# A change to a kernel

A Trainium2 kernel in raw Bass. Each change is traced through the code before it is run; then its result is given, and at the end why.

## The inputs

From the reference program:

~~~python
D_MODEL = 1024
BATCH = 1
SEQ = 512
DEPTH = 1
N_META = 16
CHUNK = 64
N_PAD = CHUNK - N_META
GLA_HEADS = 4
GLA_DK = 128
GLA_DV = 256
GLA_KEY = GLA_HEADS * GLA_DK
GLA_VAL = GLA_HEADS * GLA_DV
GATE_RANK = 16
GATE_TAU = 16.0
SSM_WIDTH = D_MODEL
SSM_GROUP = 16
SSM_GROUPS = SSM_WIDTH // SSM_GROUP
SSM_STATE = 64
D_FF = 4 * D_MODEL
EPS = 1e-6
Q_END = GLA_KEY
K_END = Q_END + GLA_KEY
V_END = K_END + GLA_VAL
R_END = V_END + GLA_VAL
A_END = R_END + GATE_RANK
U_END = A_END + SSM_WIDTH
G1_END = U_END + D_MODEL
IN_WIDTH = G1_END + D_MODEL
N_HEADS = 8
QK_NOPE_DIM = 64
QK_ROPE_DIM = 32
V_HEAD_DIM = 64
Q_LORA_RANK = 384
KV_LORA_RANK = 256
ROPE_BASE = 10000.0
Q_BLOCK = 128
QK_DIM = QK_NOPE_DIM + QK_ROPE_DIM
ATTN_WIDTH = N_HEADS * V_HEAD_DIM
CONV_CHANNELS = 512
CONV_KERNEL = 31
N_GROUPS = 4
EXPERTS_PER_GROUP = 8
TOP_K_IN_GROUP = 2
D_EXPERT = 128
IN_COLS = Q_LORA_RANK + KV_LORA_RANK + QK_ROPE_DIM + 2 * CONV_CHANNELS + 2 * D_MODEL
def setup_inputs(seed=0):
    out = dict(first_inputs(seed))
    for name, value in second_inputs(seed + 1).items():
        if name != "x":
            out[name + "_2"] = value
    return out
def setup_inputs(seed=0):
    import zlib
    import numpy as np
    out = dict(_drawn_inputs(seed))
    spreads = {}
    factors = {'a_re': 8.0,
     'b_re': 3.301,
     'b_im': 3.365,
     'c_re': 3.314,
     'c_im': 3.359,
     'b_glu': 4.515,
     'ada_b_2': 5.447,
     'norm1_g_2': 8.0,
     'norm2_g_2': 8.0,
     'q_norm_g_2': 8.0,
     'w_uq_2': 4.716,
     'kv_norm_g_2': 8.0,
     'conv_b_2': 8.0,
     'conv_ln_g_2': 8.0,
     'conv_ln_b_2': 8.0,
     'router_group_b_2': 8.0,
     'router_expert_b_2': 8.0,
     'final_norm_g_2': 2.754}
    for name, (base, spread) in spreads.items():
        noise = np.random.default_rng([zlib.crc32(name.encode()), seed]).standard_normal(out[name].shape)
        drawn = base * np.exp(spread * noise) if base else spread * noise
        out[name] = __import__('jax').numpy.asarray(drawn.astype(out[name].dtype))
    for name, factor in factors.items():
        out[name] = (out[name] * factor).astype(out[name].dtype)
    return out
~~~

## The kernel

This version passes the check below. Parts that the changes do not touch are left out, as marked.

~~~python
from contextlib import ExitStack
import math
import numpy as np
import concourse.bass as bass
from concourse import mybir
F32 = mybir.dt.float32
I32 = mybir.dt.int32
U32 = mybir.dt.uint32
F32R = mybir.dt.float32r
BF16 = mybir.dt.bfloat16
ALU = mybir.AluOpType
ACT = mybir.ActivationFunctionType
AX = mybir.AxisListType.X
EPS = 1e-6
NT = 528
RING = 3
MAGIC = 12582912.0
C1, C2, C3 = 6.28125, 0.0019350051879882812, 3.0199159819e-07
PI_IN = 3.1415925
BIG = -3.0e38
VEC = [("g_mix_pre", 8), ("b_gate", 4), ("gla_norm_g", 8), ("d_skip", 8), ("b_glu", 16), ("g_mix_post", 8),
       ("g_ffn_pre", 8), ("g_ffn_post", 8), ("c_2", 8), ("ada_b_2", 48), ("norm1_g_2", 8), ("norm2_g_2", 8),
# ... lines 23 to 28 left out
NVEC = _o
CST = [("ident", 128), ("ones", 128), ("tril", 128), ("reset", NT), ("freq", 1), ("sign", 1), ("eps", 1), ("rev4", 4), ("rev8", 8)]
# ... lines 31 to 34 left out
NCST = _o
PLAN = ([("k", i) for i in range(2)] + [("v", i) for i in range(4)] + [("q", i) for i in range(2)]
# ... lines 37 to 51 left out
NU = len(PLAN)
WHOLE = ("ada",)
NB = 7
COLS = [("ex", i) for i in range(8)] + [("dn", i) for i in range(4)]
STREAM = []
# ... lines 57 to 62 left out
ROW = 1024 + 8
MC = 128 + 2 * 12 + NB
def program(nc, W, wmoe, mcst, vecs, cst, xT, wal, wgu, bc, rw, posr, posc, xslot, yslot, out):
    ctx = ExitStack()
    with ctx:
        def sbt(name, shape, dt=F32):
            return ctx.enter_context(nc.sbuf_tensor(name, shape, dt))
        def semaphore(name):
            return ctx.enter_context(nc.semaphore(name))
        ENG = ["pe", "act", "dve", "pool", "sp"]
        sem = {e: semaphore("s_" + e) for e in ENG}
        s_ring = [semaphore(f"s_ring{i}") for i in range(RING)]
        s_gat = [semaphore(f"s_gat{i}") for i in range(RING + 3)]
        s_xs = [semaphore(f"s_xs{i}") for i in range(2)]
        s_back = [semaphore(f"s_back{i}") for i in range(4)]
        s_clear, s_scat, s_y, s_out = [semaphore("s_" + n) for n in ("clear", "scat", "y", "out")]
        queue = {e: [] for e in ENG}
        count = {e: 0 for e in ENG}
        def flat(w):
            if w is None:
                return []
            if isinstance(w, tuple):
                return [w]
            return [t for x in w for t in flat(x)]
        def emit(e, fn, w=None, inc=True):
            queue[e].append((flat(w), fn, inc))
            if inc:
                count[e] += 1
            return (sem[e], count[e])
        def now(e):
            return (sem[e], count[e])
        def step(e, fn, w=None):
            return emit(e, fn, [now(e), flat(w)])
        def act(o, i, f, w=None, **kw):
            return step("act", lambda g: g.activation(o, i, f, **kw), w)
        def tt(o, a, b, op, w=None, e="dve"):
            return step(e, lambda g: g.tensor_tensor(o, a, b, op), w)
        def ts(o, a, s1, s2, op0, op1=None, w=None, e="dve"):
            if op1 is None:
                return step(e, lambda g: g.tensor_scalar(o, a, s1, None, op0), w)
            return step(e, lambda g: g.tensor_scalar(o, a, s1, s2, op0, op1), w)
        def stt(o, a, s, b, op0, op1, w=None):
            return step("dve", lambda g: g.scalar_tensor_tensor(out=o, in0=a, scalar=s, in1=b, op0=op0, op1=op1), w)
        def cp(o, i, w=None, e="dve"):
            if e == "act":
                return act(o, i, ACT.Copy, w)
            return step(e, lambda g: g.tensor_copy(o, i), w)
        def red(o, i, op, w=None):
            return step("dve", lambda g: g.tensor_reduce(o, i, AX, op), w)
        def recip(o, i, w=None):
            return step("dve", lambda g: g.reciprocal(o, i), w)
        def zero(o, w=None, e="pool"):
            return step(e, lambda g: g.memset(o, 0.0), w)
        MUL, ADD, SUB, MAX = ALU.mult, ALU.add, ALU.subtract, ALU.max
        def mm(group, w=None):
            for n, (o, l, r, st, sp, *own) in enumerate(group):
                t = emit("pe", lambda g, o=o, l=l, r=r, st=st, sp=sp: g.matmul(
                    o, l, r, start=st, stop=sp, skip_group_check=True), [flat(w) if n == 0 else [], flat(own)],
                    n == len(group) - 1)
            return t
        def mm3(o, ls, rs, first=True, last=True, w=None):
            n = len(ls)
            out = []
            for k, ((lh, ll), (rh, rl)) in enumerate(zip(ls, rs)):
                out += [(o, lh, rh, first and k == 0, False, w[k] if w else None), (o, lh, rl, False, False),
                        (o, ll, rh, False, last and k == n - 1)]
            return out
        def tr(group, w=None):
            w = flat(w)
            for n, (o, i, idt) in enumerate(group):
                t = emit("pe", lambda g, o=o, i=i, idt=idt: g.transpose(o, i, idt), w if n == 0 else None,
                         n == len(group) - 1)
            return t
        banks = [ctx.enter_context(nc.psum_tensor(f"bank{i}", [128, 512], F32)) for i in range(8)]
        bfree = [None] * 8
        bnext = [0]
        def take():
            i = next(j % 8 for j in range(bnext[0], bnext[0] + 8) if bfree[j % 8] != "held")
            bnext[0] = i + 1
            f, bfree[i] = bfree[i], "held"
            return i, banks[i][:, :], f
        def give(i, t):
            bfree[i] = flat(t)
# ... lines 146 to 152 left out
        def load_unit(n, w):
            s = n % RING
            emit("sp", lambda g: g.dma_start(ringt[:, s, :], W[n]).then_inc(s_ring[s], 16), w, False)
        def landed(n):
            return (s_ring[n % RING], 16 * (n // RING + 1))
        ring_read = [None] * RING
        def release(n, t):
            ring_read[n % RING] = t
            if n + RING < NU:
                load_unit(n + RING, t)
        def split_unit(n):
            z = nsplit[0] % 2
            nsplit[0] += 1
            r = ringt[:, n % RING, :]
            t = act(wst[:, z, 0, :], r, ACT.Copy, [landed(n), wfree[z]])
            t = tt(wst[:, z, 1, :], r, wst[:, z, 0, :].bitcast(F32), SUB, t, low[0])
            release(n, t)
            ready[n] = (z, t)
# ... lines 171 to 185 left out
        def used(z, t):
            wfree[z] = t
# ... lines 188 to 192 left out
        ARENA = (nc.sbuf_top - base) // 32 * 8
        names = [0]
        def place(at, n, dt):
            names[0] += 1
            return nc.alloc_sbuf_tensor_at(f"a{names[0]}", [128, n], dt, offset=base + 4 * at)[:, :]
        spans = []
        def barrier():
            return [now(e) for e in ("pe", "act", "dve", "pool")]
        freed = []
        def al(*dims, dt=F32, by=("act", "dve", "pool"), top=False):
            size = int(np.prod(dims))
            n = (size + 7) // 8 * 8
# ... lines 205 to 230 left out
        def high_low(a):
            o, n, _ = where[id(a)]
            return place(o, int(np.prod(a.shape[1:])), F32R).rearrange("p (a b) -> p a b", b=a.shape[2])
        def drop(*aps, w=None):
            t = flat([barrier(), flat(w)])
            for a in aps:
                o, n, _ = where.pop(id(a))
                spans.remove((o, n))
                freed.append((o, n, t))
        def vec(name):
            o, n = VOFF[name]
            return vt[:, o:o + n]
        def con(name):
            o, n = COFF[name]
            return ct[:, o:o + n]
        n_ld = [0]
        def ld(o, i, w=None):
            s = semaphore(f"s_ld{n_ld[0]}")
            n_ld[0] += 1
            emit("sp", lambda g: g.dma_start(o, i).then_inc(s, 16), w, False)
            return (s, 16)
# ... lines 252 to 254 left out
        HT = al(8, NT)
# ... lines 256 to 262 left out
        def split(pair, src, w=None, e="dve"):
            t = act(pair[0], src, ACT.Copy, w)
            return tt(pair[1], src, pair[0].bitcast(F32), SUB, t, e)
        def sum_squares(acc, src, tmp, first, w=None):
            if first:
                return act(acc, src, ACT.Square, w)
            t = act(tmp, src, ACT.Square, [flat(w), now("dve")])
            return tt(acc, acc, tmp, ADD, t)
        def over_partitions(acc, rstd, t, dim):
            i, b, f = take()
            b = b[:, 0:acc.shape[1]]
            tm = mm([(b, ones, acc, True, True)], [t, t_c, f])
            return root(i, b, rstd, tm, dim)
        def root(i, b, rstd, tm, dim):
            t = act(rstd, b, ACT.Sqrt, [tm, t_c, now("dve")], scale=1.0 / dim, bias=con("eps"))
            give(i, t)
            return recip(rstd, rstd, t)
        def split_all(n, value, high, lower, eng=("dve", "pool")):
            t, out = [], []
            for k in range(n + 1):
                if k < n:
                    t.append(high(k, value(k)))
                if k:
                    out.append(lower(k - 1, t[k - 1], eng[(k - 1) % len(eng)]))
            return out
        def halves_of(h, l, src):
            return (lambda k, t: act(h[:, k, :], src[:, k, :], ACT.Copy, t),
                    lambda k, t, e: tt(l[:, k, :], src[:, k, :], h[:, k, :].bitcast(F32), SUB, t, e))
        def rms(src, n, acc, tmp, rstd, w, dim):
            for k in range(n):
                t = sum_squares(acc, src[:, k, :], tmp[:, k % 2, :], k == 0, w)
            return over_partitions(acc, rstd, t, dim)
# ... lines 295 to 312 left out
        def pairs(h, l, lo=0, hi=512, n=8):
            return [(h[:, k, lo:hi], l[:, k, lo:hi]) for k in range(n)]
# ... lines 315 to 339 left out
        def reduce_angle(r, th, n, w=None):
            ts(n, th, 1.0 / (2 * math.pi), MAGIC, MUL, ADD, w)
            ts(n, n, -MAGIC, None, ADD)
            stt(r, n, -C1, th, MUL, ADD)
            stt(r, n, -C2, r, MUL, ADD)
            stt(r, n, -C3, r, MUL, ADD)
            return ts(r, r, PI_IN, -PI_IN, ALU.min, MAX)
        def sin_cos(s, c, r, w):
            act(s, r, ACT.Sin, w)
            t = act(c, r, ACT.Abs)
            t = ts(c, c, -1.0, math.pi / 2, MUL, ADD, t)
            return act(c, c, ACT.Sin, t)
        K = al(4, NT)
        LA = al(4, NT)
        PW = al(9, 2, 32)
        NPW = al(9, 32)
# ... lines 356 to 359 left out
        def ssm_parameters():
# ... lines 361 to 371 left out
            for s in range(1, 8):
# ... lines 373 to 378 left out
                tt(PW[:, s + 1, 1, :], q1, q2, ADD)
            ts(NPW, PW[:, :, 0, :], -1.0, None, MUL)
            ts(L8i[:, 0, :], PW[:, 8, 1, :], -1.0, None, MUL)
            cp(L8i[:, 1, :], PW[:, 8, 1, :])
            ts(zr, lr, -1.0, None, ADD)
            tt(q1, ar, ar, MUL)
            tt(q2, ai, ai, MUL)
# ... lines 386 to 395 left out
        def to_k(j, b, t, lo, hi):
            return cp(K[:, j, lo:hi], b, t, "act")
# ... lines 398 to 407 left out
        def log_gate():
            for h in range(4):
                for lo, hi in ((0, 264), (264, NT)):
# ... lines 411 to 413 left out
                    tb = act(e1[:, h, lo:hi], b, ACT.Abs, tm, bias=bg[:, h:h + 1])
                    give(i, ts(LA[:, h, lo:hi], b, bg[:, h:h + 1], 0.0, ADD, ALU.min, tb))
            for h in range(4):
                act(e1[:, h, :], e1[:, h, :], ACT.Exp, scale=-1.0)
# ... lines 418 to 421 left out
        Q = al(4, 512)
        VV = al(4, 1024)
        VM = al(1024)
# ... lines 425 to 444 left out
        U = al(8, NT)
        O = al(8, 512)
        ex = al(3, NT)
        QK = al(4, 512)
        dc = al(2, 9)
        S = al(8, 256)
        SC = al(2, 512)
# ... lines 452 to 459 left out
        def chunks(a):
            return a.rearrange("p (c t) -> p c t", t=64)
# ... lines 462 to 482 left out
        def to_u(j, b, t, lo, hi):
            return cp(U[:, j, lo:hi], b, t, "act")
        t_oh = {}
        def head_norm(h):
            z = h % 2
            i, b, f = take()
            t = mm([(b, ones, QK[:, 2 * z + dv, :], dv == 0, dv == 1) for dv in range(2)], [pe_h[("s", h)], f])
            t = root(i, b, QK[:, 2 * z + 1, :], [t, now("pe")], 256)
            for dv in range(2):
                j = 2 * h + dv
                t_oh[h] = stt(O[:, j, :], O[:, j, :], vec("gla_norm_g")[:, j:j + 1], QK[:, 2 * z + 1, :], MUL, MUL, t)
            pe_h[h] = t_oh[h]
        rt = [LA[:, k, 0:512] for k in range(4)]
        def gate_r(j, b, t):
            z = j % 2
            act(rt[2 * z], b, ACT.Sigmoid, [t, rfree[z]])
            ta = cp(rt[2 * z + 1], b, None, "act")
            tt(rt[2 * z], rt[2 * z], rt[2 * z + 1], MUL, ta, "pool")
            rfree[z] = tt(O[:, j, :], O[:, j, :], rt[2 * z], MUL, t_oh[j // 2], "pool")
            return ta
        gla_prepare(0)
# ... lines 504 to 577 left out
        BC = al(4, 512, by=("sp",))
        t_bc = ld(BC, bc)
        tkeep = al(2, 512)
        G = [al(4, 8, 32) for _ in range(2)]
        D = [[al(2, 9, 32, top=True) for _ in range(2)] for _ in range(2)]
        Pt = al(2, 288)
        KT = al(8, 128, top=True)
# ... lines 585 to 588 left out
        def b16(a):
            return a.unsqueeze(2).to_broadcast([128, 32, 16])
# ... lines 591 to 598 left out
        def weights_in(cb, w):
            pw = [PW[:, 7::-1, k, 4 * cb:4 * cb + 4].rearrange("p j g -> p g j").unsqueeze(3).to_broadcast([128, 4, 8, 16])
                  for k in range(2)]
            bb = [x[:, 4 * cb:4 * cb + 4, :].unsqueeze(2).to_broadcast([128, 4, 8, 16]) for x in (br, bi_)]
            t1, t2 = [tw[:, k, :].rearrange("p (g j h) -> p g j h", g=4, j=8) for k in range(2)]
            for k, (x, y, op) in enumerate(((0, 1, SUB), (1, 0, ADD))):
                tt(t1, pw[0], bb[x], MUL)
                tt(t2, pw[1], bb[y], MUL)
                for hf in range(2):
                    p = slice(64 * hf, 64 * hf + 64)
                    t = tt(G[k][p, :, :, 16 * hf:16 * hf + 16], t1[p], t2[p], op, [t_z, w])
            return t
        def weights_out(hb, d, w, e):
            def powers(a):
                return a[:, :, 2 * hb:2 * hb + 2].rearrange("p j g -> p g j").unsqueeze(3).to_broadcast([128, 2, 9, 16])
            pr, pi, npr = powers(PW[:, :, 0, :]), powers(PW[:, :, 1, :]), powers(NPW)
            c_r, c_i = [x[:, 2 * hb:2 * hb + 2, :].unsqueeze(2).to_broadcast([128, 2, 9, 16]) for x in (cr, ci)]
            tmp = Pt if e == "pool" else tw
            t1, t2 = [tmp[:, k, 0:288].rearrange("p (g j h) -> p g j h", g=2, j=9) for k in range(2)]
            for k, (x, cx, cy) in enumerate(((pr, c_r, c_i), (npr, c_i, c_r))):
# ... lines 619 to 624 left out
        after = {"g": None, "d": None, "s": None, "y": None}
        t_d = [weights_out(0, D[0], None, "dve"), weights_out(1, D[1], None, "pool")]
        t_g = weights_in(0, None)
        head_norm(3)
        drop(QK, P32)
        SX = al(67, 2, 32)
        GT = [al(4, 128) for _ in range(4)]
        US = [al(132) for _ in range(4)]
        for cb in range(8):
# ... lines 634 to 661 left out
            if cb < 7:
                t_d = [weights_out(2 * cb + 2 + k, D[k], after["d"], "pool") for k in range(2)]
                t_g = weights_in(cb + 1, after["g"])
            b0, s0, f0 = take()
# ... lines 666 to 680 left out
        SZ = al(8, 512, by=("act",))
# ... lines 682 to 689 left out
        dread = [after["d"], after["d"], None, None]
        td0 = [weights_out(hb, D[hb], dread[hb], "pool") for hb in range(2)]
        low[0] = "pool"
        for i in range(2, 4):
            linear("r", i, gate_r, xr, t_xn)
        t_o = now("pool")
        for i in range(4):
            linear("zg", i, lambda j, b, t: act(SZ[:, j, :], b, ACT.Sigmoid, t), xr, t_xn)
        drop(LA)
        t_zg = now("act")
        for _ in range(2):
            D.append([al(2, 9, 32, by=("pool", "dve")) for _ in range(2)])
            for a in D[-1]:
                t_z = zero(a)
        gt = al(2, 512, by=("act", "dve"))
        def gelu(j):
            y, x = U[:, j, 16:NT], gt[:, j % 2, :]
            t = act(x, y, ACT.Square, now("dve"))
            ts(x, x, 0.044715, 1.0, MUL, ADD, t)
            t = tt(x, x, y, MUL)
            t = act(x, x, ACT.Sigmoid, t, scale=2 * math.sqrt(2 / math.pi))
            tt(y, x, y, MUL, t)
        def out_weights(cb):
            return [weights_out(hb, D[hb % 4], dread[hb % 4], "dve" if hb % 2 else "pool") for hb in (2 * cb, 2 * cb + 1)]
        td = td0
        for cb in range(8):
# ... lines 716 to 738 left out
        MX = SZ
# ... lines 740 to 750 left out
        def e_z(j, b, t):
            held[j] = act(sg[j % 2], b, ACT.Sigmoid, [t, free[j % 2]])
            return held[j]
        def e_a(j, b, t):
            free[j % 2] = stt(sg[2 + j % 2], b, bgl[:, j:j + 1], sg[j % 2], ADD, MUL, [t, held[j]])
            return free[j % 2]
        def e_b(j, b, t):
            ta = act(sg[4 + j % 2], b, ACT.Sigmoid, [t, now("dve")], bias=bgl[:, 8 + j:9 + j])
            tt(sg[2 + j % 2], sg[2 + j % 2], sg[4 + j % 2], MUL, ta)
            t = tt(MX[:, j, :], MX[:, j, :], sg[2 + j % 2], ADD)
            t_mx.append(split((mh[:, j, :], ml[:, j, :]), MX[:, j, :], t))
            return ta
# ... lines 763 to 767 left out
        XR = al(8, 512, by=("sp",))
        t_xr = [ld(XR[:, 4 * i:4 * i + 4, :], xT[:, 4 * i:4 * i + 4, 16:NT]) for i in range(2)]
        X = XR
        nrm = al(4, 512, by=("act", "dve"))
        rs = nrm[:, 3, :]
        def out_block(Z, j, b, t):
            t = cp(Z[:, j, :], b, t, "act")
            sum_squares(nrm[:, 2, :], Z[:, j, :], nrm[:, j % 2, :], j == 0)
            return t
        def add_norm(Z, g, w):
            t = over_partitions(nrm[:, 2, :], rs, [now("dve"), now("act")], 1024)
            i, b, f = take()
            tp = []
            for k in range(8):
                t1 = stt(Z[:, k, :], Z[:, k, :], g[:, k:k + 1], rs, MUL, MUL, [t, w])
                t2 = tt(X[:, k, :], X[:, k, :], Z[:, k, :], ADD, t1, "pool" if k % 2 else "dve")
                ta = act(nrm[:, k % 3, :], X[:, k, :], ACT.Square, [t2, tp[k - 3] if k > 2 else now("pe")])
                tp.append(mm([(b, ones, nrm[:, k % 3, :], k == 0, k == 7)], [ta, f]))
            return root(i, b, rs, tp[7], 1024)
        Z = al(8, 512, by=("act", "dve"))
# ... lines 788 to 796 left out
        adab = al(2048, by=("dve",))
        ft = nrm
        cact = small[:, 0:8]
        ta = act(cact, vec("c_2"), ACT.Sigmoid)
        t_ca = tt(cact, cact, vec("c_2"), MUL, ta)
        ffree = [None] * 2
        pe_f = [None]
        def relu2(j, b, t):
            z = j % 2
            r, q = ft[:, 2 * z, :], ft[:, 2 * z + 1, :]
            k = j % 16
            ta = act(r, b, ACT.Relu, [t, ffree[z], pe_f[0]])
            tb = act(fh[:, k, :], r, ACT.Square)
            tt(q, r, r, MUL, ta)
            ffree[z] = tt(fl[:, k, :], q, fh[:, k, :].bitcast(F32), SUB, tb)
            return ta
        def ada_unit():
            i = PLAN[upos[0]][1]
            n, u, tu = unit("ada", i)
            q, k = i // 8, i % 8
            if k == 0:
                t = ts(adab, u, cact[:, 0:1], None, MUL, None, [tu, t_ca, now("pe") if q else None])
            else:
                t = stt(adab, u, cact[:, k:k + 1], adab, MUL, ADD, tu)
            release(n, t)
            if k == 7:
                bi, b, f = take()
                tm = mm([(b[:, j:j + 1], adab[:, 128 * j:128 * j + 128], ones[:, 0:1], True, True) for j in range(16)], [t, f])
                give(bi, tt(adat[:, 16 * q:16 * q + 16], b[:, 0:16], vec("ada_b_2")[:, 16 * q:16 * q + 16], ADD, tm))
        for hf in range(2):
            for i in range(16):
                if i < 8:
                    linear("f1", 8 * hf + i, relu2, pairs(hh, hl), t_hn)
                    if i == 7:
                        t_h1 = [now("act"), now("dve")]
                else:
                    c, kg = (i - 8) // 2, (i - 8) % 2
                    z, u, tu = unit("f2", 8 * hf + i - 8)
                    u = u.rearrange("p a (k m) -> p a k m", k=8)
                    if kg == 0:
                        pair = [take() for _ in range(2)]
                    for j, (bi, b, f) in enumerate(pair):
                        ls = [(u[:, 0, k, 128 * j:128 * j + 128], u[:, 1, k, 128 * j:128 * j + 128]) for k in range(8)]
                        t = mm(mm3(b, ls, pairs(fh[:, 8 * kg:8 * kg + 8], fl[:, 8 * kg:8 * kg + 8]), kg == 0, kg == 1),
                               [tu, t_h1, f])
                        if kg == 1:
                            o = Z[:, 2 * c + j, :]
                            if hf == 0:
                                give(bi, cp(o, b, [t, t_hn], "act"))
                            else:
                                t2 = tt(o, o, b, ADD, [t, now("act")])
                                give(bi, t2)
                                jj = 2 * c + j
                                sum_squares(nrm[:, 2, :], o, nrm[:, jj % 2, :], jj == 0, t2)
                    used(z, t)
                    pe_f[0] = t
                if PLAN[upos[0]][0] == "ada":
                    ada_unit()
        drop(hh, hl, fh, fl, adab)
        t_rs = add_norm(Z, vec("g_ffn_post"), None)
        drop(Z)
        ada = [adat[:, 8 * k:8 * k + 8] for k in range(6)]
        g1, g2 = small[:, 8:16], small[:, 56:64]
        for gs, gn, sc in ((g1, "norm1_g_2", ada[1]), (g2, "norm2_g_2", ada[4])):
            ts(gs, sc, 1.0, None, ADD)
            tt(gs, gs, vec(gn), MUL)
        def modulate(tmp, k, gs, t):
            return stt(tmp, X[:, k, :], gs[:, k:k + 1], rs, MUL, MUL, t)
        hh, hl = al(8, 512, dt=F32R, by=("act",)), al(8, 512, dt=F32R, by=("dve",))
        mt = al(8, 512, by=("dve",))
        t_hb = split_all(
            8, lambda k: modulate(mt[:, k, :], k, g1, t_rs),
            lambda k, t: act(hh[:, k, :], mt[:, k, :], ACT.Identity, t, bias=ada[0][:, k:k + 1]),
            lambda k, t, e: stt(hl[:, k, :], mt[:, k, :], ada[0][:, k:k + 1], hh[:, k, :].bitcast(F32), ADD, SUB, t))
        drop(mt)
        hb = pairs(hh, hl)
        LAT = al(5, 512, by=("act",), top=True)
        KP = al(2, 512, by=("dve",))
        TR = al(3, 512, by=("dve", "act"))
        CU = al(4, 542, by=("act", "pool"))
        CA = al(4, 512, by=("act", "dve"))
        kpe = al(512, by=("dve",))
        pos_f = al(516, by=("dve",), top=True)
        pint = al(516, by=("sp",), top=True)
        MKf = al(1024, by=("dve",))
        MK = MKf.bitcast(BF16).rearrange("p (m k) -> p m k", m=4)
        t_z = zero(CU[:, :, 0:30])
        pi32 = pint.bitcast(I32)
        t_pos = [ld(pi32[:, 0:512], posr), ld(pi32[:, 512:516], posc)]
        cp(pos_f, pi32, t_pos)
        PR = TR[:, 2, :]
        ts(PR, pos_f[:, 0:512], con("freq"), None, MUL)
        t = reduce_angle(PR, PR, TR[:, 0, :])
        t = sin_cos(TR[:, 1, :], TR[:, 0, :], PR, t)
        t_tr = ts(TR[:, 1, :], TR[:, 1, :], con("sign"), None, MUL, None, t)
        for m in range(4):
            t_mk = ts(MK[:, m, :], pos_f[:, 0:512], pos_f[:, 512 + m:513 + m], BIG, ALU.is_gt, MUL)
        drop(pos_f, pint)
        def rope(o, b, w):
            tt(KP[64:96, 0, :], b[64:96, :], TR[64:96, 0, :], MUL, [w, t_tr])
            t = tt(KP[64:96, 1, :], b[96:128, :], TR[96:128, 1, :], MUL)
            tt(o, KP[64:96, 0, :], KP[64:96, 1, :], ADD)
            return t
        def e_lat(j, b, t):
            if j < 5:
                return cp(LAT[:, j, :], b, t, "act")
            return rope(kpe[64:96, :], b, t)
        low[0] = "pool"
        def e_cin(j, b, t):
            if j < 4:
                return cp(CA[:, j, :], b, t, "act")
            o = CU[:, j - 4, 30:542]
            t = act(o, b, ACT.Sigmoid, [t, t_z])
            tt(o, o, CA[:, j - 4, :], MUL, t)
            return t
        cw = vec("conv_w_2").rearrange("p (c k) -> p c k", k=31)
        CO = CA
        def convolve(c):
            for k in range(31):
                i = CU[:, c, k:k + 512]
                if k == 0:
                    t = ts(CO[:, c, :], i, cw[:, c, 0:1], vec("conv_b_2")[:, c:c + 1], MUL, ADD)
                else:
                    t = stt(CO[:, c, :], i, cw[:, c, k:k + 1], CO[:, c, :], MUL, ADD)
            return t
        for i in range(4):
            linear("cin", i, e_cin, hb, t_hb)
            if i == 2:
                convolve(0)
        convolve(1)
        for i in range(3):
            linear("lat", i, e_lat, hb, t_hb)
        t_kpe0 = now("dve")
        t_lat0 = now("act")
        acc = al(2, 512, by=("act",))
        t_sq = []
        for lo, n in ((0, 3), (3, 2)):
            for k in range(n):
                t = sum_squares(acc[:, lo // 3, :], LAT[:, lo + k, :], nrm[:, k % 2, :], k == 0, t_lat0)
            t_sq.append(t)
        GA = al(8, 512, by=("act",))
        def gates_a(i):
            linear("ga", i, lambda j, b, t: act(GA[:, j, :], b, ACT.Sigmoid, t), hb, t_hb)
        gates_a(0)
        lat = {lo: (al(n, 512, dt=F32R, by=("act",)), al(n, 512, dt=F32R, by=("dve",))) for lo, n in ((3, 2), (0, 3))}
        for lo, n, name, dim in ((0, 3, "q_norm_g_2", 384), (3, 2, "kv_norm_g_2", 256)):
            t = over_partitions(acc[:, lo // 3, :], rs, t_sq[lo // 3], dim)
            gates_a(1 + lo // 3)
            for k in range(n):
                t = stt(LAT[:, lo + k, :], LAT[:, lo + k, :], vec(name)[:, k:k + 1], rs, MUL, MUL, t)
                t_lat = split((lat[lo][0][:, k, :], lat[lo][1][:, k, :]), LAT[:, lo + k, :], t)
        drop(LAT, acc)
        for c in range(2, 4):
            t_co = convolve(c)
        gates_a(3)
        GC = al(8, 512, by=("act",))
        for i in range(4):
            linear("gc", i, lambda j, b, t: act(GC[:, j, :], b, ACT.Sigmoid, t), hb, t_hb)
        t_ga = now("act")
        low[0] = "dve"
        drop(hh, hl, CU)
        QH = al(8, 512, by=("act", "dve"))
        KH = al(8, 512, by=("act", "pool"))
        V2 = al(4, 512, by=("act",))
        cp(KH[64:96, :, :], kpe[64:96, :].unsqueeze(1).to_broadcast([32, 8, 512]), t_kpe0, "pool")
        t_kpe = now("pool")
        def e_q(h, b, t):
            ta = cp(QH[0:64, h, :], b[0:64, :], t, "act")
            return [ta, rope(QH[64:96, h, :], b, t)]
        for i in range(2):
            linear("uq", i, e_q, pairs(*lat[0], n=3), t_lat, 3, 1536)
        t_rope = now("dve")
        zkv, u, tu = unit("kv", 0)
        u = u.rearrange("p a (k m) -> p a k m", k=2)
        kvp = pairs(*lat[3], n=2)
        for h in range(8):
            i, b, f = take()
            ls = [(u[:, 0, k, 64 * h:64 * h + 64], u[:, 1, k, 64 * h:64 * h + 64]) for k in range(2)]
            t = mm(mm3(b[0:64, :], ls, kvp), [tu, t_lat, f])
            give(i, cp(KH[0:64, h, :], b[0:64, :], t, "act"))
        t_qk = [now("act"), t_rope, t_kpe]
        drop(KP, TR, kpe, *lat[0])
        QF = high_low(QH)
        ath, atl = QF[:, 0::2, :], QF[:, 1::2, :]
        PB = [[al(512, by=("dve", "act")) for _ in range(4)] for _ in range(2)]
        PT = [al(512, by=("act",)) for _ in range(4)]
        st = small[:, 16:32].rearrange("p (z c) -> p z c", z=2)
        scale = 96.0 ** -0.5
        t_pt = [None, None]
        sc, probs, t_as = {}, {}, []
        def scores(h):
            sc[h] = []
            for m in range(4):
                i, b, f = take()
                sc[h].append((i, b, mm([(b, QH[0:96, h, 128 * m:128 * m + 128], KH[0:96, h, :], True, True)], [t_qk, f])))
        def soften(h):
            z = h % 2
            probs[h] = []
            for m, (i, b, t) in enumerate(sc[h]):
                p = PB[z][m]
                t = stt(p, b, scale, MK[:, m, :], MUL, ADD, [t, t_pt[z]])
                give(i, t)
                mx, sm = st[:, z, m:m + 1], st[:, z, 4 + m:5 + m]
                red(mx, p, MAX)
                t = ts(mx, mx, -1.0, None, MUL)
                probs[h].append(act(p, p, ACT.Exp, t, bias=mx, accum_out=sm))
        def normalise(h):
            z = h % 2
            t = recip(st[:, z, 4:8], st[:, z, 4:8], probs[h][3])
            return [ts(PB[z][m], PB[z][m], st[:, z, 4 + m:5 + m], None, MUL, None, t, "pool" if m % 2 else "dve")
                    for m in range(4)]
        def conv_out(c):
            tt(CO[:, c, :], CO[:, c, :], rs, MUL, t_cr)
            t = ts(CO[:, c, :], CO[:, c, :], vec("conv_ln_g_2")[:, c:c + 1], vec("conv_ln_b_2")[:, c:c + 1], MUL, ADD)
            ta = act(nrm[:, c % 2, :], CO[:, c, :], ACT.Sigmoid, t)
            return tt(CO[:, c, :], CO[:, c, :], nrm[:, c % 2, :], MUL, ta, "pool")
        scores(0)
        soften(0)
        for m in range(4):
            i, b, f = take()
            r = [(u[:, 0, k, 512:1024], u[:, 1, k, 512:1024]) for k in range(2)]
            t = mm(mm3(b, [(x[:, 128 * m:128 * m + 128], y[:, 128 * m:128 * m + 128]) for x, y in kvp], r), [f])
            t_v2 = cp(V2[:, m, :], b, t, "act")
            give(i, t_v2)
        used(zkv, t)
        im, bm, f = take()
        t_mean = mm([(bm, ones, CO[:, c, :], c == 0, c == 3) for c in range(4)], [t_co, f])
        t_pv = None
        for h in range(8):
            z = h % 2
            t_p = normalise(h)
            if h < 7:
                scores(h + 1)
            for kb in range(4):
                i, b, f = take()
                t_pt[z] = tr([(b[:, 128 * m:128 * m + 128], PB[z][m][:, 128 * kb:128 * kb + 128], ident) for m in range(4)],
                             [t_p, f])
                t = cp(PT[kb], b, [t_pt[z], t_pv], "act")
                give(i, t)
            if h < 7:
                soften(h + 1)
            if h % 2 == 0:
                ia, ba, fa = take()
            o = ba[64 * (h % 2):64 * (h % 2) + 64, :]
            t_pv = mm([(o, V2[:, kb, 64 * h:64 * h + 64], PT[kb], kb == 0, kb == 3) for kb in range(4)], [t, t_v2, fa])
            if h % 2:
                t = act(ath[:, h // 2, :], ba, ACT.Copy, t_pv)
                t_as.append(tt(atl[:, h // 2, :], ba, ath[:, h // 2, :].bitcast(F32), SUB, t))
                give(ia, t_as[-1])
            if h == 0:
                for c in range(4):
                    t = stt(CO[:, c, :], bm, -1.0 / 512, CO[:, c, :], MUL, ADD, t_mean)
                give(im, t)
                for c in range(4):
                    t_sq = sum_squares(nrm[:, 2, :], CO[:, c, :], nrm[:, c % 2, :], c == 0, t)
            elif h == 1:
                t_cr = over_partitions(nrm[:, 2, :], rs, t_sq, 512)
            elif h < 6:
                t_cs = conv_out(h - 2)
        drop(*lat[3], KH, V2, *PB[0], *PB[1], *PT)
        cvh, cvl = al(4, 512, dt=F32R, by=("act",)), al(4, 512, dt=F32R, by=("dve",))
        t_cv = split_all(4, lambda k: t_cs, *halves_of(cvh, cvl, CO), eng=("dve",))
        mh, ml = al(8, 512, dt=F32R, by=("act",)), high_low(GA)
        for i in range(2):
            linear("oa", i, lambda j, b, t: tt(GA[:, j, :], b, GA[:, j, :], MUL, [t, t_ga]), pairs(ath, atl, n=4), t_as, 4)
        t_mx = []
        def e_yc(j, b, t):
            t1 = tt(GC[:, j, :], b, GC[:, j, :], MUL, [t, t_ga])
            t = tt(GA[:, j, :], GA[:, j, :], GC[:, j, :], ADD)
            t_mx.append(split((mh[:, j, :], ml[:, j, :]), GA[:, j, :], t))
            return t1
        for i in range(2):
            linear("oc", i, e_yc, pairs(cvh, cvl, n=4), t_cv, 4)
        def e_res(j, b, t):
            t = stt(X[:, j, :], b, ada[2][:, j:j + 1], X[:, j, :], MUL, ADD, t)
            sum_squares(nrm[:, 2, :], X[:, j, :], nrm[:, j % 2, :], j == 0, t)
            return t
        for i in range(4):
            linear("wo2", i, e_res, pairs(mh, ml), t_mx)
        t_rs = over_partitions(nrm[:, 2, :], rs, [now("dve"), now("act")], 1024)
        drop(QH, cvh, cvl, mh, GA, GC, CA, MKf)
        HB = al(8, 512, by=("dve", "act"))
        RW = al(8, 36, by=("sp",))
        MCT = al(MC, by=("sp",))
        t_rw = [ld(RW, rw), ld(MCT, mcst)]
        t_hbs = []
        for k in range(8):
            t = modulate(HB[:, k, :], k, g2, t_rs)
            t_hbs.append(act(HB[:, k, :], HB[:, k, :], ACT.Identity, t, bias=ada[3][:, k:k + 1]))
        t_hb = t_hbs[7]
        i, b, f = take()
        t = mm([(b[0:36, :], RW[:, k, :], HB[:, k, :], k == 0, k == 7, t_hbs[k]) for k in range(8)], [t_rw, f])
        LT = al(512, by=("dve",))
        t_l = cp(LT[0:36, :], b[0:36, :], t)
        give(i, t_l)
        i, b, f = take()
        t = tr([(b[:, 36 * m:36 * m + 36], LT[0:36, 128 * m:128 * m + 128], ident[0:36, 0:36]) for m in range(4)], [t_l, f])
        L = al(4, 36, by=("dve",))
        rbv = vec("rb").unsqueeze(1).to_broadcast([128, 4, 36])
        t = tt(L, b[:, 0:144].rearrange("p (m c) -> p m c", m=4), rbv, ADD, t)
        give(i, t)
        HT = al(4, ROW, by=("act", "dve"))
        def turn_tokens(m):
            for hf in range(2):
                i, b, f = take()
                t = tr([(b[:, 128 * k:128 * k + 128], HB[:, 4 * hf + k, 128 * m:128 * m + 128], ident) for k in range(4)],
                       [t_hb, f])
                t = cp(HT[:, m, 512 * hf:512 * hf + 512], b, t, "act")
                give(i, t)
            return t
        turn_tokens(0)
        LG = L[:, :, 0:4]
        def bc_(a, n):
            return a.unsqueeze(2).to_broadcast([128, 4, n])
        def first_max(oh, v, m, n, rev):
            tt(oh, v, bc_(m, n), ALU.is_equal)
            tt(oh, oh, rev.unsqueeze(1).to_broadcast([128, 4, n]), MUL)
            red(km, oh, MAX)
            return tt(oh, oh, bc_(km, n), ALU.is_equal)
        RT = al(640, by=("dve", "act"))
        ro = [0]
        def piece(*dims):
            n = int(np.prod(dims))
            a = RT[:, ro[0]:ro[0] + n]
            ro[0] += n
            if len(dims) == 2:
                a = a.rearrange("p (a b) -> p a b", b=dims[1])
            if len(dims) == 3:
                a = a.rearrange("p (a b c) -> p a b c", b=dims[1], c=dims[2])
            return a
        gm, km, sg_, gv, m1, m2, sw_ = [piece(4) for _ in range(7)]
        og_, eg = piece(4, 4), piece(4, 4)
        es, es2, exx, o1, o2, wn = [piece(4, 8) for _ in range(6)]
        tmp4 = piece(4, 8, 4)
        rk = piece(8, 4)
        nb, s4, s128 = piece(4), piece(4), piece(4)
        bgr, sl = piece(NB), piece(4)
        ixf = piece(NB, 12)
        IX = al(NB * 12 + 4, by=("dve",)).bitcast(I32)
        red(gm, LG, MAX)
        tt(eg, LG, bc_(gm, 4), SUB)
        first_max(og_, LG, gm, 4, con("rev4"))
        i, b, f = take()
        ogf = og_.rearrange("p m g -> p (m g)")
        t = mm([(b[:, 0:16], MCT[:, 0:128], ogf, True, True), (b[:, 16:32], ones, ogf, True, True)], [now("dve"), t_rw, f])
        turn_tokens(1)
        t = cp(rk, b[:, 0:32].rearrange("p (m g) -> p m g", g=4), t)
        give(i, t)
        for m in range(1, 4):
            tt(rk[:, m, :], rk[:, m, :], rk[:, 3 + m, :], ADD)
            tt(rk[:, 4 + m, :], rk[:, 4 + m, :], rk[:, 3 + m, :], ADD)
        ng = rk[:, 7, :]
        ts(nb, ng, 0.0, None, ALU.is_gt)
        for lim in (128.0, 256.0, 384.0):
            stt(nb, ng, lim, nb, ALU.is_gt, ADD)
        step("dve", lambda g: g.memset(s4[:, 0:1], 0.0))
        for q in range(3):
            tt(s4[:, q + 1:q + 2], s4[:, q:q + 1], nb[:, q:q + 1], ADD)
        blk, off, mult = MCT[:, 152:152 + NB], MCT[:, 128:140], MCT[:, 140:152]
        ts(bgr, blk, s4[:, 1:2], None, ALU.is_ge)
        for q in (2, 3):
            stt(bgr, blk, s4[:, q:q + 1], bgr, ALU.is_ge, ADD)
        tt(ixf, bgr.unsqueeze(2).to_broadcast([128, NB, 12]), mult.unsqueeze(1).to_broadcast([128, NB, 12]), MUL)
        tt(ixf, ixf, off.unsqueeze(1).to_broadcast([128, NB, 12]), ADD)
        t_ix = cp(IX[:, 4:4 + NB * 12], ixf.rearrange("p b u -> p (b u)"))
        ts(s128, s4, 128.0, None, MUL)
        tt(rk[:, 0:4, :], rk[:, 0:4, :], s128.unsqueeze(1).to_broadcast([128, 4, 4]), ADD)
        tt(rk[:, 0:4, :], rk[:, 0:4, :], og_, MUL)
        red(sl, rk[:, 0:4, :], ADD)
        cp(IX[:, 0:4], sl)
        LE = L[:, :, 4:36].rearrange("p m (g e) -> p m e g", g=4)
        tt(tmp4, LE, og_.unsqueeze(2).to_broadcast([128, 4, 8, 4]), MUL)
        red(es, tmp4, ADD)
        red(m1, es, MAX)
        t = tt(exx, es, bc_(m1, 8), SUB)
        act(eg, eg, ACT.Exp, t)
        t_e = act(exx, exx, ACT.Exp)
        turn_tokens(2)
        t_ht = turn_tokens(3)
        first_max(o1, es, m1, 8, con("rev8"))
        stt(es2, o1, BIG, es, MUL, ADD)
        red(m2, es2, MAX)
        first_max(o2, es2, m2, 8, con("rev8"))
        tt(o1, o1, o2, ADD)
        tt(wn, exx, o1, MUL, t_e)
        red(sg_, eg, ADD)
        recip(gv, sg_)
        red(sw_, wn, ADD)
        recip(sw_, sw_)
        tt(sw_, sw_, gv, MUL)
        tt(wn, wn, bc_(sw_, 8), MUL)
        t_wn = cp(HT[:, :, 1024:ROW], wn)
        XTK = al(4, 1024, by=("act",))
        ROWS = al(2, 1024, by=("act",))
        dg = al(2, 128, by=("dve",))
        dread = [None, None]
        def spread(o, v):
            for hf in range(2):
                i, b, f = take()
                for j in range(4):
                    t = ts(dg[:, j % 2, :], ident, v[:, 4 * hf + j:4 * hf + j + 1], None, MUL, None, dread[j % 2])
                    dread[j % 2] = t = mm([(b[:, 128 * j:128 * j + 128], ones, dg[:, j % 2, :], True, True)], [t, f])
                t = cp(o[:, 512 * hf:512 * hf + 512], b, t, "act")
                give(i, t)
            return t
        def turn_residual(m):
            for hf in range(2):
                i, b, f = take()
                t = tr([(b[:, 128 * k:128 * k + 128], X[:, 4 * hf + k, 128 * m:128 * m + 128], ident) for k in range(4)], f)
                t = cp(XTK[:, m, 512 * hf:512 * hf + 512], b, t, "act")
                give(i, t)
            return t
        for m in range(4):
            t_xtk = turn_residual(m)
        spread(ROWS[:, 0, :], ada[5])
        t_rows = spread(ROWS[:, 1, :], vec("final_norm_g_2"))
        drop(X, nrm, HB, LT, dg)
        def indexed(c):
            return bass.IndirectOffsetOnAxis(ap=IX[:, c:c + 1].bitcast(U32), axis=0)
        NS, NP = RING + 3, 4
        XS = al(2, ROW, by=("sp",))
        XH, XL = [al(8, 128, dt=F32R, by=("act",)) for _ in range(2)], [al(8, 128, dt=F32R, by=("dve",)) for _ in range(2)]
        w3 = [al(2, 2048, dt=F32R, by=("act", "dve")) for _ in range(NP - 2)]
        YS = al(2, 512, by=("act", "dve"))
        PD = al(2, 512, by=("act", "dve"))
        TH, TL = al(2, 256, dt=F32R, by=("act",)), al(2, 256, dt=F32R, by=("dve",))
        slots = [ringt[:, k, :] for k in range(RING)]
        sfree = ring_read + [None] * (NS - RING)
# ... lines 1225 to 1227 left out
        NG = NB * 12
        def gather(n, w=None):
            z, (k, kind, i) = n % NS, STREAM[n]
            c = 4 + 12 * k + COLS.index((kind, i))
            emit("pool", lambda g: g.indirect_dma_start(slots[z], None, wmoe, indexed(c)).then_inc(s_gat[z], 16),
                 [t_ix, sfree[z], w], False)
        def part(n):
            z, y = n % NS, n % NP
            t = act(parts[y][:, 0, :], slots[z], ACT.Copy, [(s_gat[z], 16 * (n // NS + 1)), pfree[y]])
            t = tt(parts[y][:, 1, :], slots[z], parts[y][:, 0, :].bitcast(F32), SUB, t)
            sfree[z] = t
            parted[n] = t
            if n + NS < NG:
                gather(n + NS)
        npart = [0]
        def moe_unit(*which):
            n = mpos[0]
            assert STREAM[n] == which
            mpos[0] += 1
            while npart[0] < min(n + NP, NG):
                part(npart[0])
                npart[0] += 1
            return n % NP, parts[n % NP], parted[n]
# ... lines 1251 to 1253 left out
        for m in range(4):
            emit("pool", lambda g, m=m: g.indirect_dma_start(xslot, indexed(m), HT[:, m, :], None).then_inc(s_scat, 16),
                 [t_ht, t_wn, (s_clear, 16 * NB)], False)
        slots += [al(2048, by=("pool",)) for _ in range(NS - RING)]
        for n in range(2, NS):
            gather(n, (s_xs[0], 16))
        xread = [None, None]
        tread = [None, None]
        def load_block(n):
            z = n % 2
            emit("sp", lambda g: g.dma_start(XS[:, z, :], xslot[128 * n:128 * n + 128, :]).then_inc(s_xs[z], 16),
                 [(s_scat, 64), xread[z]], False)
        t_xt = {}
        def turn_block(n):
            z = n % 2
            for hf in range(2):
                i, b, f = take()
                t = tr([(b[:, 128 * k:128 * k + 128], XS[:, z, 512 * hf + 128 * k:512 * hf + 128 * k + 128], ident)
                        for k in range(4)], [(s_xs[z], 16 * (n // 2 + 1)), f])
                b = b.rearrange("p (k m) -> p k m", k=4)
                ta = act(XH[z][:, 4 * hf:4 * hf + 4, :], b, ACT.Copy, [t, tread[z]])
                t2 = tt(XL[z][:, 4 * hf:4 * hf + 4, :], b, XH[z][:, 4 * hf:4 * hf + 4, :].bitcast(F32), SUB, ta)
                give(i, t2)
            t_xt[n] = t2
        hfree = [None, None]
        state = {}
        def gate_up(n, p, kh):
# ... lines 1281 to 1291 left out
            if kh:
                gu = b.rearrange("p (e x m) -> p e x m", e=2, x=2)
                d = PD[:, p % 2, :].rearrange("p (x e m) -> p x e m", x=2, e=2)
                ta = act(d[:, 0], gu[:, :, 0, :], ACT.Sigmoid, [t, hfree[p % 2]])
                tt(d[:, 0], d[:, 0], gu[:, :, 0, :], MUL, ta)
                t = tt(d[:, 0], d[:, 0], gu[:, :, 1, :], MUL)
# ... lines 1298 to 1300 left out
        def turn_hidden(p):
            z = p % 2
            i, b, f = take()
            hfree[z] = t = tr([(b[:, 128 * e:128 * e + 128], PD[:, z, 128 * e:128 * e + 128], ident) for e in range(2)],
                              [state["h", p], f])
            ta = act(TH[:, z, :], b[:, 0:256], ACT.Copy, [t, state.get(("d", p % 2))])
            state["t", p] = tt(TL[:, z, :], b[:, 0:256], TH[:, z, :].bitcast(F32), SUB, ta)
            give(i, state["t", p])
# ... lines 1309 to 1348 left out
        for m in range(4):
            emit("pool", lambda g, m=m: g.indirect_dma_start(HT[:, m, 0:1024], None, yslot, indexed(m)).then_inc(s_back[m], 16),
                 [(s_y, 16 * NB), (s_scat, 64)], False)
        ss = small[:, 32:40]
        def finish(m, w):
            y = HT[:, m, 0:1024]
            r = recip(ss[:, 4 + m:5 + m], ss[:, m:m + 1], w)
            t = stt(y, y, ss[:, 4 + m:5 + m], ROWS[:, 1, :], MUL, MUL, [r, t_rows])
            emit("sp", lambda g: g.dma_start(out[128 * m:128 * m + 128, :], y).then_inc(s_out, 16), t, False)
# ... lines 1358 to 1369 left out
        def play(e, g):
            seen = {}
            for w, fn, inc in queue[e]:
                for s, v in w:
                    if v > seen.get(s.name, 0):
                        g.wait_ge(s, v)
                        seen[s.name] = v
                if fn is not None:
                    ins = fn(g)
                    if inc:
                        ins.then_inc(sem[e], 1)
        @block.tensor
        def _(g):
            play("pe", g)
        @block.scalar
        def _(g):
            play("act", g)
        @block.vector
        def _(g):
            play("dve", g)
        @block.gpsimd
        def _(g):
            play("pool", g)
        @block.sync
        def _(g):
            play("sp", g)
def lay(w, n):
    K, N = w.shape
    return w.reshape(K // 128, 128, N // n, n).transpose(2, 1, 0, 3).reshape(N // n, 128, K // 128 * n)
# ... lines 1399 to 1420 left out
def layout(a):
    def col(v):
        v = v.reshape(-1)
        return v.reshape(-1, 128).T
# ... lines 1425 to 1453 left out
    W = np.stack([parts[n][i] for n, i in PLAN])
# ... lines 1455 to 1473 left out
def kernel(**inputs):
# ... lines 1475 to 1478 left out
    args = {k: nc.dram_tensor(f"in_{k}", v.shape, mybir.dt.from_np(v.dtype), kind="ExternalInput").ap()
            for k, v in arrays.items()}
    args["xslot"] = nc.dram_tensor("xslot", (128 * NB, ROW), F32, kind="Internal").ap()
    args["yslot"] = nc.dram_tensor("yslot", (128 * NB, 1024), F32, kind="Internal").ap()
    args["out"] = nc.dram_tensor("out_y", (512, 1024), F32, kind="ExternalOutput").ap()
# ... lines 1484 to 1487 left out
~~~

## The check

Each version is built for the chip and then run in the instruction-level simulator with its race detector on. The run must end, and the outputs must be finite and agree with the reference within bounds. A version can fail by a data race, a semaphore race, a deadlock, NaN or inf, wrong values, a read of memory that it has not written, or a refusal by the build. The simulator fills memory that was never written with NaN and refuses most reads of bytes that still belong to an earlier tile.

## Change 1, to the kernel above

~~~diff
--- before.py
+++ after.py
@@ -1003,12 +1003,12 @@
         def normalise(h):
             z = h % 2
             t = recip(st[:, z, 4:8], st[:, z, 4:8], probs[h][3])
-            return [ts(PB[z][m], PB[z][m], st[:, z, 4 + m:5 + m], None, MUL, None, t, "pool" if m % 2 else "dve")
+            return [ts(PB[z][m], PB[z][m], st[:, z, 4 + m:5 + m], None, MUL, None, t)
                     for m in range(4)]
         def conv_out(c):
             tt(CO[:, c, :], CO[:, c, :], rs, MUL, t_cr)
             t = ts(CO[:, c, :], CO[:, c, :], vec("conv_ln_g_2")[:, c:c + 1], vec("conv_ln_b_2")[:, c:c + 1], MUL, ADD)
-            ta = act(nrm[:, c % 2, :], CO[:, c, :], ACT.Sigmoid, t)
+            ta = act(nrm[:, c % 2, :], CO[:, c, :], ACT.Sigmoid, [t, t_cs])
             return tt(CO[:, c, :], CO[:, c, :], nrm[:, c % 2, :], MUL, ta, "pool")
         scores(0)
         soften(0)
@@ -1021,7 +1021,7 @@
         used(zkv, t)
         im, bm, f = take()
         t_mean = mm([(bm, ones, CO[:, c, :], c == 0, c == 3) for c in range(4)], [t_co, f])
-        t_pv = None
+        t_pv = t_cs = None
         for h in range(8):
             z = h % 2
             t_p = normalise(h)
~~~

### Trace

1. The diff, by hunk.
 - `normalise`: the `ts` on `PB[z][m]` loses `"pool" if m % 2 else "dve"`, so all four run on dve. It touches `PB`, `st` and the pool and dve counts.
 - `conv_out`: the Sigmoid that writes `nrm[:, c % 2, :]` waits on `[t, t_cs]` instead of `t`.
 - Before the head loop: `t_pv = t_cs = None`.

2. Arguments. `ts(o, a, s1, s2, op0, op1=None, w=None, e="dve")` receives s2=None, op0=MUL, op1=None, w=t. That is the two-operand form on dve. PB and the `[128,1]` scalar `st` are SBUF fp32, the form m=0 and m=2 already had, so the operands are legal on VectorE.

3. Name binding. `conv_out` assigns no `t_cs`, so it reads the variable of `program`. The first call is at h=2, after the None assignment. `flat` turns None into an empty list. Values seen: h=2 (c=0) None; h=3 (c=1) pool token of c=0; h=4 (c=2) token of c=1; h=5 (c=3) token of c=2. No unbound name.

4. Are the probabilities complete when dve scales them? `recip` waits on `probs[h][3]`, the last of four Exps. Each act step waits on `now("act")`, so that count covers all four Exps and their `accum_out`. The four `ts` wait on the reciprocal, and each also waits on the preceding dve count. The same-engine read-after-write that the Trainium skill's VectorE page warns about (DRAIN does not make it safe) is covered by these semaphore waits.

5. Are the transposes and the PB reuse ordered? `tr` waits on `t_p`, four dve tokens, the largest being m=3. For h=0, z=0: the PE reads PB[0] after m=3. soften(2), run in trip h=1, rewrites PB[0] with `t_pt[0]`, the last transpose of h=0, as a wait. h=7 uses z=1 and starts no soften. PB is ordered on every trip.

6. Is `st` safe? soften(h+2) writes mx and then act writes sm. The act waits on a dve negation later than all dve scalings of head h. The pool no longer reads `st` at all. Closed.

7. What did the removed pool work order? Before, a pool scaling of head h waited on the earlier pool product of `conv_out`; the PE waited on that scaling, and act waited on the PE through `cp(PT[kb], b, [t_pt[z], t_pv], "act")`. So act's writes of nrm were behind the pool's reads of nrm. That chain is gone. Is nrm now overwritten too early?
 c=0 writes nrm 0, read by pool token A. c=1 writes nrm 1 and waits on A. c=2 rewrites nrm 0 and waits on token B, and the pool step of B itself waits on A, so the c=0 read is done. c=3 rewrites nrm 1 and waits on token C, whose chain includes B. Both reuses are ordered.

8. First use of those slots: at h=0 `sum_squares` wrote nrm 0 and 1, and dve read them in `tt(acc, acc, tmp, ADD)`. The c=0 Sigmoid waits on a later dve token `t`. Closed.

9. Could the new wait close a cycle? act at c=1 waits on pool A, which needs only the c=0 Sigmoid, already earlier on act. The same holds for c=2 and c=3. The pool in this loop waits only on act and on its own count. No cycle.

10. Other places that may have leaned on the chain.
 - CO: the pool writes slice c, and dve moves to slice c+1. The later reader is `split_all(4, lambda k: t_cs, ...)`, where t_cs is the c=3 token; act waits on it, and the dve lower half waits on act. The pool steps are chained, so all four slices are covered.
 - nrm after the loop: `e_res` squares into nrm on act, after those act waits on the c=3 token.
 - rs: pool does not read it; dve does, and `root` waits on `now("dve")`.
 - KH rows 64:96, written by pool: every scores matmul names `t_qk`, which holds `t_kpe`.
 - ath and atl over QH: head pair h-1, h is overwritten only after `t_pv` of odd h, while scores(h+1) reads another head.
 - `drop(*lat[3], KH, V2, ...)` takes `barrier()`, with the current pool count, which includes c=3.

11. `unit` and `linear` are partly left out, but their split tokens are explicit and `low[0]` is already "dve" here; no changed line touches the ring or `wst`. PSUM use is unchanged: the scaling has SBUF operands only.

12. Weighing. Values are the same products on another engine. The riskiest access is act's rewrite of `nrm[:, 0, :]` at c=2 against the pool read at c=0; `[t, t_cs]` closes it through the pool's chained count. No fault was found, so a pass is forecast.

Verdict before the run: it passes the check (chance of passing: 96 in 100).

### Result

The version passed the check.

## Why change 1 passed

A near version failed with a data race:

~~~text
RaceCondition: Single-core race (core 0)
WRITE(a64_112) without proper synchronization with prior op READ(a64_112) which is Pool instruction #274, but this WRITE is only synchronized with Pool instructions through #273.
Prior Instruction I-15932 :  PL TensorTensor wait:S[s_act]>=649 out=[dt.float32@a78_126_set:[[2048, 128], [1, 512]]] in=[dt.float32@a78_126_set:[[2048, 128], [1, 512]], dt.float32@a64_112_set:[[2048, 128], [1, 512]]] op=AluOpType.mult  update:S[s_pool]++1
[cut]
~~~

From that version to this one:

~~~diff
--- before.py
+++ after.py
@@ -1009,5 +1009,5 @@
             tt(CO[:, c, :], CO[:, c, :], rs, MUL, t_cr)
             t = ts(CO[:, c, :], CO[:, c, :], vec("conv_ln_g_2")[:, c:c + 1], vec("conv_ln_b_2")[:, c:c + 1], MUL, ADD)
-            ta = act(nrm[:, c % 2, :], CO[:, c, :], ACT.Sigmoid, t)
+            ta = act(nrm[:, c % 2, :], CO[:, c, :], ACT.Sigmoid, [t, t_cs])
             return tt(CO[:, c, :], CO[:, c, :], nrm[:, c % 2, :], MUL, ta, "pool")
         scores(0)
@@ -1022,5 +1022,5 @@
         im, bm, f = take()
         t_mean = mm([(bm, ones, CO[:, c, :], c == 0, c == 3) for c in range(4)], [t_co, f])
-        t_pv = None
+        t_pv = t_cs = None
         for h in range(8):
             z = h % 2
~~~

The fragile place is the reuse of `nrm[:, c % 2, :]` in `conv_out`. Act writes it with the Sigmoid, and pool reads it in the closing product. Two calls later, act writes the same slice again.

In the starting kernel the odd `normalise` scalings on pool protected this reuse. The scaling of trip h=3 follows the c=0 product. The transposes wait on that scaling through `t_p`, and act's `cp(PT[kb], b, [t_pt[z], t_pv], "act")` waits on the transposes. With all scalings on dve, that route is gone.

The near version has `ta = act(..., ACT.Sigmoid, t)`, where `t` is only a dve token. Its message names a Pool mult that reads a 2048-element-row tile, with the overwriting op synchronized only through Pool #273. The writer is not printed. It is likely the c=2 Sigmoid against the c=0 read: the last pool step emitted before c=0 is the `KH[64:96, :, :]` copy, whose token every scores matmul holds through `t_qk`.

Here `[t, t_cs]` makes c=2 wait on the c=1 product. That product follows the c=0 product by the `now("pool")` in `step`. `t_pv = t_cs = None` supplies a value for the first call. The rule comes from the code and the message: an overwrite by another engine needs a semaphore path from the last reader.

On a chip. No chip run of this version is shown, and a pass in the simulator leaves that open.

The trace in hindsight. The forecast was right. Step 7 decided it: it named the lost route from pool through the PE to act, then showed c=2 waiting on token B and c=3 on token C, with the pool steps chained. The near version's message confirms that losing the route without the new wait is a race. Steps 3 and 9 close the first call with None and the absence of a cycle, and the pass agrees. Recounted: `t_cs` values at h=2 to 5, slices 0, 1, 0, 1, `soften(2)` in trip h=1, and the reads of `t_kpe`. Step 11 touches left-out `unit` and `linear`, but the verdict does not rest on them.

To carry over. When work is moved off an engine, list the waits on that work that also ordered its queue's earlier reads, and check that each buffer those reads used has another path to its next writer, as `[t, t_cs]` gives `nrm` here.
